# Weight stream with a six-slot raw ring whose memory is shared with the low halves, beside a three-slot ring of high halves

A Trainium2 kernel in raw Bass, reviewed for correctness before it was run.

## The reference

~~~python
import jax, jax.numpy as jnp
from jax import lax
import numpy as np
D_MODEL = 1024
BATCH = 1
SEQ = 256
DEPTH = 2
HEAD_DIM = 64
GROUP_HEADS = 4
GROUP_WIDTH = GROUP_HEADS * HEAD_DIM
N_GROUPS = 4
MIX_WIDTH = N_GROUPS * GROUP_WIDTH
ROPE_THETA = 10000.0
EPS = 1e-6
Q_BLOCK = 128
NEG = -1e30
MLA_Q_RANK = 192
MLA_KV_RANK = 128
MLA_NOPE = 64
MLA_ROPE = 32
MLA_V = 64
MLA_QK = MLA_NOPE + MLA_ROPE
SWA_KV_HEADS = 2
WINDOW = 128
MOBA_BLOCK = 256
MOBA_TOPK = 3
D_FF = 2816
CONV_WIDTH = 3
PLE_DIM = 256
SB_COLS = 3 * GROUP_WIDTH
MLA_COLS = MLA_Q_RANK + MLA_KV_RANK + MLA_ROPE
SWA_COLS = GROUP_WIDTH + 2 * SWA_KV_HEADS * HEAD_DIM
MOBA_COLS = 3 * GROUP_WIDTH
OFF_SB = 0
OFF_MLA = OFF_SB + SB_COLS
OFF_SWA = OFF_MLA + MLA_COLS
OFF_MOBA = OFF_SWA + SWA_COLS
N_IN = OFF_MOBA + MOBA_COLS
kernel_name = 'hybrid_parallel_head_groups_block'
def rms_norm(x, g):
    xf = x.astype(jnp.float32)
    y = xf * lax.rsqrt(jnp.mean(xf * xf, axis=-1, keepdims=True) + EPS)
    return (y * g.astype(jnp.float32)).astype(x.dtype)
def rope(x, pos):
    half = x.shape[-1] // 2
    inv = ROPE_THETA ** (-jnp.arange(half, dtype=jnp.float32) / half)
    ang = pos.astype(jnp.float32)[..., None] * inv
    cos = jnp.cos(ang)[:, :, None, :]
    sin = jnp.sin(ang)[:, :, None, :]
    xf = x.astype(jnp.float32)
    x1, x2 = xf[..., :half], xf[..., half:]
    return jnp.concatenate([x1 * cos - x2 * sin, x2 * cos + x1 * sin], axis=-1).astype(x.dtype)
def map_query_blocks(fn, q):
    B, S, H, d = q.shape
    nq = S // Q_BLOCK
    qb = q.reshape(B, nq, Q_BLOCK, H, d).transpose(1, 0, 2, 3, 4)
    out = lax.map(fn, (qb, jnp.arange(nq)))
    return out.transpose(1, 0, 2, 3, 4).reshape(B, S, H, out.shape[-1])
def stick_breaking_attn(q, k, v):
    S = q.shape[1]
    scale = q.shape[-1] ** -0.5
    kpos = jnp.arange(S)
    def block(args):
        qb, i = args
        qpos = i * Q_BLOCK + jnp.arange(Q_BLOCK)
        z = jnp.einsum('bqhd,bshd->bhqs', qb, k, preferred_element_type=jnp.float32) * scale
        mask = kpos[None, :] < qpos[:, None]
        log_beta = jax.nn.log_sigmoid(z)
        log_keep = jnp.where(mask, jax.nn.log_sigmoid(-z), 0.0)
        shifted = jnp.concatenate([log_keep[..., 1:], jnp.zeros_like(log_keep[..., :1])], axis=-1)
        tail = lax.cumsum(shifted, axis=3, reverse=True)
        w = jnp.where(mask, jnp.exp(log_beta + tail), 0.0).astype(v.dtype)
        return jnp.einsum('bhqs,bshd->bqhd', w, v)
    return map_query_blocks(block, q)
def causal_softmax_attn(q, k, v):
    S = q.shape[1]
    scale = q.shape[-1] ** -0.5
    kpos = jnp.arange(S)
    def block(args):
        qb, i = args
        qpos = i * Q_BLOCK + jnp.arange(Q_BLOCK)
        s = jnp.einsum('bqhd,bshd->bhqs', qb, k, preferred_element_type=jnp.float32) * scale
        s = jnp.where(kpos[None, :] <= qpos[:, None], s, NEG)
        pr = jax.nn.softmax(s, axis=-1).astype(v.dtype)
        return jnp.einsum('bhqs,bshd->bqhd', pr, v)
    return map_query_blocks(block, q)
def sliding_window_sink_attn(q, k, v, sinks):
    B, S, Hq, d = q.shape
    Hkv = k.shape[2]
    G = Hq // Hkv
    nb = S // WINDOW
    scale = d ** -0.5
    qb = q.reshape(B, nb, WINDOW, Hkv, G, d)
    kb = k.reshape(B, nb, WINDOW, Hkv, d)
    vb = v.reshape(B, nb, WINDOW, Hkv, d)
    pad = ((0, 0), (1, 0), (0, 0), (0, 0), (0, 0))
    kcat = jnp.concatenate([jnp.pad(kb, pad)[:, :-1], kb], axis=2)
    vcat = jnp.concatenate([jnp.pad(vb, pad)[:, :-1], vb], axis=2)
    s = jnp.einsum('bnqkgd,bnskd->bnkgqs', qb, kcat, preferred_element_type=jnp.float32) * scale
    qi = jnp.arange(WINDOW)[:, None] + WINDOW
    si = jnp.arange(2 * WINDOW)[None, :]
    band = (si <= qi) & (qi - si < WINDOW)
    has_prev = (jnp.arange(nb)[:, None, None] > 0) | (si[None] >= WINDOW)
    mask = band[None] & has_prev
    s = jnp.where(mask[None, :, None, None], s, NEG)
    sink = sinks.astype(jnp.float32).reshape(Hkv, G)[None, None, :, :, None, None]
    sink = jnp.broadcast_to(sink, s.shape[:-1] + (1,))
    pr = jax.nn.softmax(jnp.concatenate([s, sink], axis=-1), axis=-1)[..., :-1].astype(v.dtype)
    o = jnp.einsum('bnkgqs,bnskd->bnqkgd', pr, vcat)
    return o.reshape(B, S, Hq, d)
def moba_attn(q, k, v):
    B, S, H, d = q.shape
    nblk = -(-S // MOBA_BLOCK)
    s_pad = nblk * MOBA_BLOCK
    padw = ((0, 0), (0, s_pad - S), (0, 0), (0, 0))
    kblk = jnp.pad(k, padw).reshape(B, nblk, MOBA_BLOCK, H, d).transpose(0, 3, 1, 2, 4)
    vblk = jnp.pad(v, padw).reshape(B, nblk, MOBA_BLOCK, H, d).transpose(0, 3, 1, 2, 4)
    kmean = jnp.mean(kblk.astype(jnp.float32), axis=3)
    top = min(MOBA_TOPK, nblk)
    scale = d ** -0.5
    b_idx = jnp.arange(B)[:, None, None, None]
    h_idx = jnp.arange(H)[None, :, None, None]
    blk_ids = jnp.arange(nblk)
    def block(args):
        qb, i = args
        qh = qb.transpose(0, 2, 1, 3)
        own = (i * Q_BLOCK) // MOBA_BLOCK
        qpos = i * Q_BLOCK + jnp.arange(Q_BLOCK)
        gate = jnp.einsum('bhqd,bhnd->bhqn', qh.astype(jnp.float32), kmean)
        gate = jnp.where(blk_ids < own, gate, NEG)
        _, top_idx = lax.top_k(gate, top)
        valid = jnp.arange(top) < own
        ksel = kblk[b_idx, h_idx, top_idx]
        vsel = vblk[b_idx, h_idx, top_idx]
        s_sel = jnp.einsum('bhqd,bhqjsd->bhqjs', qh, ksel, preferred_element_type=jnp.float32) * scale
        s_sel = jnp.where(valid[:, None], s_sel, NEG)
        k_own = lax.dynamic_index_in_dim(kblk, own, axis=2, keepdims=False)
        v_own = lax.dynamic_index_in_dim(vblk, own, axis=2, keepdims=False)
        s_own = jnp.einsum('bhqd,bhsd->bhqs', qh, k_own, preferred_element_type=jnp.float32) * scale
        own_pos = own * MOBA_BLOCK + jnp.arange(MOBA_BLOCK)
        s_own = jnp.where(own_pos[None, :] <= qpos[:, None], s_own, NEG)
        n_sel = top * MOBA_BLOCK
        logits = jnp.concatenate([s_sel.reshape(B, H, Q_BLOCK, n_sel), s_own], axis=-1)
        pr = jax.nn.softmax(logits, axis=-1).astype(v.dtype)
        p_sel = pr[..., :n_sel].reshape(B, H, Q_BLOCK, top, MOBA_BLOCK)
        o = (jnp.einsum('bhqjs,bhqjsd->bhqd', p_sel, vsel)
             + jnp.einsum('bhqs,bhsd->bhqd', pr[..., n_sel:], v_own))
        return o.transpose(0, 2, 1, 3)
    return map_query_blocks(block, q)
def causal_depthwise_conv(u, w, b):
    C = u.shape[-1]
    y = lax.conv_general_dilated(u, w[:, None, :].astype(u.dtype), window_strides=(1,),
                                 padding=[(CONV_WIDTH - 1, 0)],
                                 dimension_numbers=('NWC', 'WIO', 'NWC'),
                                 feature_group_count=C)
    return y + b.astype(u.dtype)
def setup_inputs(seed: int = 0) -> dict:
    key = jax.random.key(seed)
    ks = jax.random.split(key, 32)
    f32 = jnp.float32
    def nrm(k, shape, fan_in):
        return jax.random.normal(k, shape, f32) * (fan_in ** -0.5)
    def gain(k, shape):
        return 1.0 + 0.05 * jax.random.normal(k, shape, f32)
    L = DEPTH
    return {
        'x': jax.random.normal(ks[0], (BATCH, SEQ, D_MODEL), f32),
        'p': jax.random.normal(ks[1], (DEPTH, BATCH, SEQ, PLE_DIM), f32),
        'positions': jnp.tile(jnp.arange(SEQ, dtype=jnp.int32)[None, :], (BATCH, 1)),
        'attn_norm': gain(ks[2], (L, D_MODEL)),
        'w_in': nrm(ks[3], (L, D_MODEL, N_IN), D_MODEL),
        'mla_q_norm': gain(ks[4], (L, MLA_Q_RANK)),
        'mla_w_uq': nrm(ks[5], (L, MLA_Q_RANK, GROUP_HEADS * MLA_QK), MLA_Q_RANK),
        'mla_kv_norm': gain(ks[6], (L, MLA_KV_RANK)),
        'mla_w_ukv': nrm(ks[7], (L, MLA_KV_RANK, GROUP_HEADS * (MLA_NOPE + MLA_V)), MLA_KV_RANK),
        'mla_q_gain': gain(ks[8], (L, MLA_QK)),
        'mla_k_gain': gain(ks[9], (L, MLA_QK)),
        'swa_q_gain': gain(ks[10], (L, HEAD_DIM)),
        'swa_k_gain': gain(ks[11], (L, HEAD_DIM)),
        'swa_sinks': 0.5 * jax.random.normal(ks[12], (L, GROUP_HEADS), f32),
        'moba_q_gain': gain(ks[13], (L, HEAD_DIM)),
        'moba_k_gain': gain(ks[14], (L, HEAD_DIM)),
        'group_norm': gain(ks[15], (L, MIX_WIDTH)),
        'w_o': nrm(ks[16], (L, MIX_WIDTH, D_MODEL), MIX_WIDTH * 2 * DEPTH),
        'ffn_norm': gain(ks[17], (L, D_MODEL)),
        'w_up': nrm(ks[18], (L, D_MODEL, 2 * D_FF), D_MODEL),
        'conv_w': nrm(ks[19], (L, CONV_WIDTH, 2 * D_FF), CONV_WIDTH),
        'conv_b': 0.01 * jax.random.normal(ks[20], (L, 2 * D_FF), f32),
        'w_down': nrm(ks[21], (L, D_FF, D_MODEL), D_FF * 2 * DEPTH),
        'ple_proj': nrm(ks[22], (L, PLE_DIM, D_MODEL), PLE_DIM * 2 * DEPTH),
        'ple_gate': nrm(ks[23], (L, D_MODEL, D_MODEL), D_MODEL),
    }
def reference(x, p, positions, attn_norm, w_in, mla_q_norm, mla_w_uq, mla_kv_norm, mla_w_ukv,
              mla_q_gain, mla_k_gain, swa_q_gain, swa_k_gain, swa_sinks, moba_q_gain, moba_k_gain,
              group_norm, w_o, ffn_norm, w_up, conv_w, conv_b, w_down, ple_proj, ple_gate):
    B, S, _ = x.shape
    H = GROUP_HEADS
    for i in range(DEPTH):
        h = rms_norm(x, attn_norm[i])
        proj = h @ w_in[i]
        sb = proj[..., OFF_SB:OFF_SB + SB_COLS].reshape(B, S, 3, H, HEAD_DIM)
        o_a = stick_breaking_attn(sb[:, :, 0], sb[:, :, 1], sb[:, :, 2])
        mla = proj[..., OFF_MLA:OFF_MLA + MLA_COLS]
        c_q = rms_norm(mla[..., :MLA_Q_RANK], mla_q_norm[i])
        c_kv = rms_norm(mla[..., MLA_Q_RANK:MLA_Q_RANK + MLA_KV_RANK], mla_kv_norm[i])
        k_pe = mla[..., MLA_Q_RANK + MLA_KV_RANK:]
        q_m = (c_q @ mla_w_uq[i]).reshape(B, S, H, MLA_QK)
        kv_m = (c_kv @ mla_w_ukv[i]).reshape(B, S, H, MLA_NOPE + MLA_V)
        k_m = jnp.concatenate([kv_m[..., :MLA_NOPE],
                               jnp.broadcast_to(k_pe[:, :, None, :], (B, S, H, MLA_ROPE))], axis=-1)
        v_m = kv_m[..., MLA_NOPE:]
        q_m = rms_norm(q_m, mla_q_gain[i])
        k_m = rms_norm(k_m, mla_k_gain[i])
        q_m = jnp.concatenate([q_m[..., :MLA_NOPE], rope(q_m[..., MLA_NOPE:], positions)], axis=-1)
        k_m = jnp.concatenate([k_m[..., :MLA_NOPE], rope(k_m[..., MLA_NOPE:], positions)], axis=-1)
        o_b = causal_softmax_attn(q_m, k_m, v_m)
        swa = proj[..., OFF_SWA:OFF_SWA + SWA_COLS]
        kvw = SWA_KV_HEADS * HEAD_DIM
        q_c = swa[..., :GROUP_WIDTH].reshape(B, S, H, HEAD_DIM)
        k_c = swa[..., GROUP_WIDTH:GROUP_WIDTH + kvw].reshape(B, S, SWA_KV_HEADS, HEAD_DIM)
        v_c = swa[..., GROUP_WIDTH + kvw:].reshape(B, S, SWA_KV_HEADS, HEAD_DIM)
        q_c = rope(rms_norm(q_c, swa_q_gain[i]), positions)
        k_c = rope(rms_norm(k_c, swa_k_gain[i]), positions)
        o_c = sliding_window_sink_attn(q_c, k_c, v_c, swa_sinks[i])
        mb = proj[..., OFF_MOBA:OFF_MOBA + MOBA_COLS].reshape(B, S, 3, H, HEAD_DIM)
        q_d = rope(rms_norm(mb[:, :, 0], moba_q_gain[i]), positions)
        k_d = rope(rms_norm(mb[:, :, 1], moba_k_gain[i]), positions)
        o_d = moba_attn(q_d, k_d, mb[:, :, 2])
        groups = jnp.stack([o_a.reshape(B, S, GROUP_WIDTH), o_b.reshape(B, S, GROUP_WIDTH),
                            o_c.reshape(B, S, GROUP_WIDTH), o_d.reshape(B, S, GROUP_WIDTH)], axis=2)
        groups = rms_norm(groups, group_norm[i].reshape(N_GROUPS, GROUP_WIDTH))
        x = x + groups.reshape(B, S, MIX_WIDTH) @ w_o[i]
        h = rms_norm(x, ffn_norm[i])
        u = causal_depthwise_conv(h @ w_up[i], conv_w[i], conv_b[i])
        x = x + (jax.nn.silu(u[..., :D_FF]) * u[..., D_FF:]) @ w_down[i]
        x = x + (p[i] @ ple_proj[i]) * jax.nn.sigmoid(x @ ple_gate[i])
    return x
_drawn_inputs = setup_inputs
def setup_inputs(seed=0):
    import zlib
    import numpy as np
    out = dict(_drawn_inputs(seed))
    spreads = {}
    factors = {'mla_q_norm': 4.667,
     'mla_q_gain': 4.278,
     'mla_k_gain': 4.526,
     'swa_q_gain': 4.066,
     'swa_k_gain': 4.485,
     'swa_sinks': 64.0,
     'moba_q_gain': 4.8,
     'moba_k_gain': 4.567,
     'conv_b': 8.0}
    for name, (base, spread) in spreads.items():
        noise = np.random.default_rng([zlib.crc32(name.encode()), seed]).standard_normal(out[name].shape)
        drawn = base * np.exp(spread * noise) if base else spread * noise
        out[name] = __import__('jax').numpy.asarray(drawn.astype(out[name].dtype))
    for name, factor in factors.items():
        out[name] = (out[name] * factor).astype(out[name].dtype)
    return out
~~~

## The kernel before

This version passed the check below.

Parts that the change does not touch are left out, as marked.

~~~python
from contextlib import ExitStack
import numpy as np
import concourse.bass as bass
from concourse import mybir
F32 = mybir.dt.float32
F32R = mybir.dt.float32r
BF16 = mybir.dt.bfloat16
I32 = mybir.dt.int32
ALU = mybir.AluOpType
ACT = mybir.ActivationFunctionType
AX = mybir.AxisListType
P = 128
D = 1024
SEQ = 256
DEPTH = 2
TT = SEQ // P
KT = D // P
H = 4
HD = 64
GW = H * HD
ROPE_THETA = 10000.0
EPS = 1e-6
NEG = -1e30
QR, KVR = 192, 128
NOPE, PE_DIM = 64, 32
QK = NOPE + PE_DIM
DFF = 2816
FT = DFF // P
PLE = 256
OFF_SB, OFF_MLA = 0, 3 * GW
OFF_SWA = OFF_MLA + QR + KVR + PE_DIM
OFF_MOBA = OFF_SWA + GW + 2 * 2 * HD
MLA_COLS = QR + KVR + PE_DIM
SB, MLA, SWA, MOBA = range(4)
G_ATTN, G_FFN, G_GROUP = 0, D, 2 * D
S_SWAQ, S_SWAK, S_MOBAQ, S_MOBAK = 0, 64, 128, 192
S_MLAQ, S_MLAK = 256, 256 + QK
S_QN = S_MLAK + QK
S_KVN = S_QN + QR
S_SINK = S_KVN + KVR
S_ALL = S_SINK + H
RING = 3
(M_MLA_A, M_MLA_B, M_SB_Q, M_SB_K, M_SB_V, M_MOBA_Q, M_MOBA_K, M_SWA_Q, M_SWA_KV, M_MOBA_V
 ) = range(10)
WIN_PARTS = [(OFF_MLA, MLA_COLS, 0, KT // 2), (OFF_MLA, MLA_COLS, KT // 2, KT // 2),
             (OFF_SB, 256, 0, KT), (OFF_SB + 256, 256, 0, KT), (OFF_SB + 512, 256, 0, KT),
             (OFF_MOBA, 256, 0, KT), (OFF_MOBA + 256, 256, 0, KT),
             (OFF_SWA, 256, 0, KT), (OFF_SWA + 256, 256, 0, KT), (OFF_MOBA + 512, 256, 0, KT)]
WO_ROWS = [(0, 2), (2, 2), (6, 1), (7, 1), (4, 2)]
GATE_ROWS = [(0, 1), (1, 2), (3, 1), (4, 2), (6, 2)]
U_WO = len(WIN_PARTS)
U_FFN = U_WO + len(WO_ROWS)
WHOLE = U_FFN
STEPS = FT // 2
LOOP_FROM = 3
LOOPS = (STEPS - LOOP_FROM) // 2
U_LOOP = U_FFN + 2 + 3 * (LOOP_FROM - 1)
U_AFTER = U_LOOP + 6 * LOOPS
U_PROJ = U_AFTER
U_DOWN = U_PROJ + 1
U_GATE = U_DOWN + 1
UNITS = U_GATE + len(GATE_ROWS)
SPLIT = UNITS - WHOLE
assert UNITS % RING == 0 and LOOPS * 2 + LOOP_FROM == STEPS and WHOLE % RING == 0
MAGIC = 1.5 * 2.0 ** 23
TWO_PI = [6.28125, 0.0019353071693331003, 1.0253691153482577e-11]
SLOT = 2048
COLS = ([n * w for _, w, _, n in WIN_PARTS] + [n * D for _, n in WO_ROWS]
        + [SLOT] * (U_GATE - U_FFN) + [n * D for _, n in GATE_ROWS])
assert len(COLS) == UNITS and max(COLS) == SLOT
def unit_gate(s):
    return U_FFN + 3 * s - (1 if s else 0)
_at = [0]
# ... lines 74 to 76 left out
ST_X = _cols(8)
ST_L = _cols(8)
ST_PE = _cols(2)
ST_M = _cols(32)
ST_B = _cols(32)
ST_S = _cols(24)
RS_MLA, RS_MOBA, RS_SWA = _cols(8), _cols(8), _cols(8)
MX = _cols(8)
NB = _cols(8)
SNK = _cols(8)
DENS = [_cols(8) for _ in range(3)]
RDEN = _cols(8)
ST_G = _cols(16)
ST_ALL = _at[0]
GROUP_ORDER = [SB, MLA, MOBA, SWA]
PER_LAYER = {
# ... lines 93 to 100 left out
    "sb_log": 3, "sb_soft": 3, "sb_minus": 3, "sb_probs": 3, "groups_T": 4, "mix_ready": 4,
    "wo_done": 3, "x_mid": 4, "tap2": 4 * STEPS, "tap1": 4 * STEPS, "conv_done": 4 * STEPS,
    "silu": STEPS, "prod": STEPS, "g_high": STEPS, "g_low": STEPS, "p_T": 1, "pT_high": 1,
    "pT_low": 1, "down_done": 3, "x_mlp": 4, "gate_ready": 3, "sigmoid": 4, "ple_term": 4,
    "x_done": 4, "tables": 1, "sg_landed": 16, "uq_landed": 16, "uq2_landed": 16,
    "ukv_landed": 16, "conv_landed": 16, "p_landed": 16, "ng_landed": 16, "gain_landed": 16,
}
PAIRED = (0, 2, 1, 3)
GROUPED = (0, 1, 2, 3)
PART_BANKS = (5, 4, 6)
PART_COLS = (slice(512, 1024), slice(0, 512), slice(1024, 1536))
PARTS = 3
# ... lines 113 to 115 left out
    heads = order[part:part + 2]
    return slice(H + heads[0], H + heads[1] + 1, heads[1] - heads[0])
def build(nc, x_in, p_in, positions, w_in, w_uq, w_ukv, norm_gains, small_gains, w_o, w_up,
          conv_rows, w_down, ple_proj, ple_gate, out):
    with ExitStack() as ctx:
        def sb(name, shape, dt=F32):
            return ctx.enter_context(nc.sbuf_tensor(name, shape, dt))
        def sem(name):
            return ctx.enter_context(nc.semaphore(name))
        raw = sb("raw", [P, RING, SLOT])
        wh = sb("wh", [P, RING, SLOT], F32R)
        wl = sb("wl", [P, RING, SLOT], F32R)
        x = sb("x", [P, TT, D])
        hn = sb("hn", [P, TT, D])
        hT = sb("hT", [P, KT, SEQ])
        hT_h = sb("hT_h", [P, KT, SEQ], F32R)
        hT_l = sb("hT_l", [P, KT, SEQ], F32R)
        gT_h = sb("gT_h", [P, 2, 2, SEQ], F32R)
        gT_l = sb("gT_l", [P, 2, 2, SEQ], F32R)
        pT_h = sb("pT_h", [P, 2, SEQ], F32R)
        pT_l = sb("pT_l", [P, 2, SEQ], F32R)
# ... lines 137 to 174 left out
        ps = ctx.enter_context(nc.psum_tensor("ps", [P, 8, 512], F32))
        mk = qkT_moba[:].rearrange("p k n -> p (k n)")[:, 0:TT * H * QK].rearrange(
            "p (t h n) -> p t h n", t=TT, h=H)
        mq = lat[:, 0:768].rearrange("p (t h n) -> p t h n", t=TT, h=H)
        cT = lat[:, 768:1536].rearrange("p (k n) -> p k n", k=3)
        mkv = pr[:, 0].rearrange("p t (h n) -> p t h n", h=H)
        sb_e, sb_sp = pb, pt
        cv = [pb[:, 0:1024].rearrange("p (a n) -> p a n", a=4),
              pt[:, 0:1024].rearrange("p (a n) -> p a n", a=4)]
        tmp2 = tmp[:].rearrange("p (t n) -> p t n", t=TT)
        raw_landed = [sem(f"raw_landed{n}") for n in range(RING)]
        h_made = sem("h_made")
        l_made = sem("l_made")
        w_used = sem("w_used")
        x_landed = [sem(f"x_landed{t}") for t in range(TT)]
        pos_landed = sem("pos_landed")
        out_landed = sem("out_landed")
        consts_made = sem("consts_made")
        rope_step, rope_arg, rope_sin = sem("rope_step"), sem("rope_arg"), sem("rope_sin")
        rope_done = sem("rope_done")
        dve_step, pool_step = sem("dve_step"), sem("pool_step")
        F = {name: sem(name) for name in PER_LAYER}
        block = ctx.enter_context(nc.Block())
        def before(layer):
            return {name: layer * count for name, count in PER_LAYER.items()}
        def quarter(i):
# ... lines 201 to 204 left out
        def per_head(ap, width):
            return ap.unsqueeze(2).broadcast_to([P, ap.shape[1], width])
        def unit_done(eng, layer, u, turn=0):
            eng.wait_ge(w_used, turn * 6 + (layer * UNITS + u + 1 + RING))
        def split_count(layer, u):
            return layer * SPLIT + max(u + 1 - WHOLE, 0)
        @block.sync
        def _(sp):
            for t in range(TT):
                sp.dma_start(x[:, t, :], x_in[0, t * P:(t + 1) * P, :]).then_inc(x_landed[t], 16)
            for layer in range(DEPTH):
                base = before(layer)
                def load(src, u, turn=0):
                    slot, k = u % RING, src.shape[1]
                    before = u - RING
                    if 0 <= before < WHOLE:
                        sp.wait_ge(w_used, layer * UNITS + (before + 1 + RING))
                    elif before >= WHOLE:
                        sp.wait_ge(l_made, turn * 6 + split_count(layer, before))
                    elif layer:
                        sp.wait_ge(l_made, split_count(layer - 1, before + UNITS))
                    sp.dma_start(raw[:, slot, 0:COLS[u]].rearrange("p (k n) -> p k n", k=k),
                                 src).then_inc(raw_landed[slot], 16)
                def rows(w, k, n):
                    return w[layer][k * P:(k + n) * P, :].rearrange("(k p) n -> p k n", p=P)
                def load_up(s, half, u, turn=0):
                    w = w_up[layer].rearrange("(k p) n -> p k n", p=P)
                    load(w[:, :, bass.ds(s * 256 + half * DFF, 256)], u, turn)
                def load_down(s, u, turn=0):
                    load(w_down[layer][bass.ds(s * 256, 256), :].rearrange(
                        "(k p) n -> p k n", p=P), u, turn)
                for u, (c, w, k, n) in enumerate(WIN_PARTS):
                    load(rows(w_in, k, n)[:, :, c:c + w], u)
                for n, (k, m) in enumerate(WO_ROWS):
                    load(rows(w_o, k, m), U_WO + n)
                for s in range(LOOP_FROM):
                    for half in range(2):
                        load_up(s, half, unit_gate(s) + half)
                    if s:
                        load_down(s - 1, unit_gate(s) + 2)
                with sp.Fori(0, LOOPS) as turn:
                    for j in range(2):
                        u = unit_gate(LOOP_FROM + j)
                        for half in range(2):
                            load_up(turn * 2 + (LOOP_FROM + j), half, u + half, turn)
                        load_down(turn * 2 + (LOOP_FROM + j - 1), u + 2, turn)
                load(rows(ple_proj, 0, 2), U_PROJ)
                load_down(STEPS - 1, U_DOWN)
                for n, (k, m) in enumerate(GATE_ROWS):
                    load(rows(ple_gate, k, m), U_GATE + n)
            for i in range(4):
                t, c = quarter(i)
                sp.wait_ge(F["x_done"], 4 * (DEPTH - 1) + i + 1)
                sp.dma_start(out[0, t * P:(t + 1) * P, c], x[:, t, c]).then_inc(out_landed, 16)
            sp.wait_ge(out_landed, 16 * 4)
        @block.gpsimd
        def _(pool):
            for t, v in ((neg_half, -0.5), (ident, 0.0), (causal, 0.0), (above, 0.0),
                         (neg_tri, -1.0), (neg_ones, -1.0)):
                pool.memset(t[:], v).then_inc(consts_made, 1)
            for j in range(HD // 2):
                freq = float(np.float32(ROPE_THETA ** (-2.0 * j / HD)))
                last = pool.memset(inv_freq[:, j:j + 1], freq)
            last.then_inc(consts_made, 1)
            pool.wait_ge(consts_made, 7)
            for t, op, fill, sign in ((ident, ALU.not_equal, 1.0, 1), (causal, ALU.is_ge, NEG, 1),
                                      (above, ALU.is_gt, NEG, -1), (neg_tri, ALU.is_ge, 0.0, 1)):
                pool.affine_select(out=t[:], in_=t[:], compare_op=op, fill=fill, base=0,
                                   pattern=[[-sign, P]], channel_multiplier=sign
                                   ).then_inc(consts_made, 1)
            pool.wait_ge(consts_made, 8)
            pool.tensor_copy(ident_b[:], ident[:]).then_inc(consts_made, 1)
            steps = [0]
            def chained(ins):
                steps[0] += 1
                ins.then_inc(pool_step, 1)
                pool.wait_ge(pool_step, steps[0])
            def mean(a, n, width):
                return pool.tensor_scalar(stat(a, n), stat(a, n), 1.0 / width, EPS, ALU.mult,
                                          ALU.add)
            def inverse_root(a, n):
                return pool.tensor_tensor(stat(a + n, n), stat(a, n), neg_half[:, 0:n], ALU.pow)
            for layer in range(DEPTH):
                base = before(layer)
                def low(u, turn=0):
                    slot, n = u % RING, COLS[u]
                    pool.wait_ge(h_made, turn * 6 + split_count(layer, u))
                    pool.wait_ge(w_used, turn * 6 + (layer * UNITS + u + 1))
                    pool.tensor_tensor(wl[:, slot, 0:n], raw[:, slot, 0:n],
                                       wh[:, slot, 0:n].bitcast(F32), ALU.subtract
                                       ).then_inc(l_made, 1)
                def x_root(n):
                    pool.wait_ge(F["x_squared"], base["x_squared"] + 4 * n + 4)
                    chained(pool.tensor_tensor(stat(ST_X + 4, TT), stat(ST_X, TT),
                                               stat(ST_X + 2, TT), ALU.add))
                    chained(mean(ST_X + 4, TT, D))
                    inverse_root(ST_X + 4, TT).then_inc(F["roots"], 1)
                def group_root(n):
                    pool.wait_ge(F["group_sq"], base["group_sq"] + TT * (n + 1))
                    chained(mean(ST_G + 4 * n, TT, GW))
                    inverse_root(ST_G + 4 * n, TT).then_inc(F["roots"], 1)
                def query_scale(rs, r, width):
                    pool.tensor_scalar(stat(rs, 8).rearrange("p (t h) -> p t h", t=TT), r,
                                       width ** -0.5, 0.0, ALU.mult, ALU.add
                                       ).then_inc(F["roots"], 1)
                def heads_root(a, kh, rs, n):
                    m = TT * (H + kh)
                    pool.wait_ge(F["sums_ready"], base["sums_ready"] + n)
                    chained(mean(a, m, HD))
                    chained(inverse_root(a, m))
# ... lines 315 to 317 left out
                def make_tables():
                    for i, c in enumerate((S_SWAQ, S_SWAK, S_MOBAQ, S_MOBAK)):
                        def gain(a, n):
                            return sg[:, a:a + n].unsqueeze(1).broadcast_to([P, TT, n])
                        for o, table, g in (
                                (gc[:, i], rope_c[:], gain(c, HD)),
                                (gs[:, i, :, 0:32], rope_s[:, :, 0:32], gain(c + 32, 32)),
                                (gs[:, i, :, 32:64], rope_s[:, :, 32:64], gain(c, 32))):
                            last = pool.tensor_tensor(o, table, g, ALU.mult)
                    last.then_inc(F["tables"], 1)
                if layer == 0:
                    pool.wait_ge(F["sg_landed"], base["sg_landed"] + 16)
                    pool.wait_ge(rope_done, 1)
                    make_tables()
                pool.wait_ge(F["sums_ready"], base["sums_ready"] + 1)
                mean(ST_L, 2, QR)
                chained(mean(ST_L + 2, 2, KVR))
                inverse_root(ST_L, 4).then_inc(F["roots"], 1)
                pool.wait_ge(F["sums_ready"], base["sums_ready"] + 2)
                ssk = stat(ST_M + 8, 8).rearrange("p (t h) -> p t h", t=TT)
                chained(pool.tensor_tensor(ssk, ssk, stat(ST_PE, 2).unsqueeze(2)
                                           .broadcast_to([P, TT, H]), ALU.add))
                chained(mean(ST_M, 16, QK))
# ... lines 341 to 349 left out
                for u in range(U_FFN + 2, U_LOOP):
                    low(u)
                with pool.Fori(0, LOOPS) as turn:
                    for u in range(U_LOOP, U_LOOP + 6):
                        low(u, turn)
                for u in range(U_AFTER, UNITS):
                    low(u)
                if layer + 1 < DEPTH:
                    pool.wait_ge(F["sg_landed"], 16 * (layer + 2))
                    make_tables()
        @block.scalar
        def _(act):
# ... lines 362 to 375 left out
                t, c = quarter(i)
                return act.activation(hn[:, t, c], x[:, t, c], ACT.Square,
                                      accum_out=stat(ST_X + i))
            for i in (0, 2, 1, 3):
                act.wait_ge(x_landed[i % 2], 16)
                x_square(i).then_inc(F["x_squared"], 1)
            for layer in range(DEPTH):
                base = before(layer)
                def high(u, turn=0):
                    slot, n = u % RING, COLS[u]
                    act.wait_ge(raw_landed[slot],
                                (turn * (6 // RING) + (layer * (UNITS // RING) + u // RING + 1)) * 16)
                    act.wait_ge(w_used, turn * 6 + (layer * UNITS + u + 1))
                    act.activation(wh[:, slot, 0:n], raw[:, slot, 0:n], ACT.Copy
                                   ).then_inc(h_made, 1)
                def x_high(n, bank):
                    for k in range(4):
                        half, t = divmod(k, 2)
                        act.wait_ge(F["xT_ready"], base["xT_ready"] + n + 4 + k + 1)
                        act.activation(hT_h[:, 4 * half:4 * half + 4, t * P:(t + 1) * P],
                                       ps[:, bank + k, :].rearrange("p (k n) -> p k n", k=4),
                                       ACT.Copy).then_inc(F["xT_high"], 1)
                def copied(dst, src, ready, n, done, **kw):
                    if ready == "unit":
                        unit_done(act, layer, n)
                    else:
                        act.wait_ge(F[ready], base[ready] + n)
                    act.activation(dst, src, ACT.Copy, **kw).then_inc(F[done], 1)
                def exps(g, rs, den, order=PAIRED):
                    if g:
# ... lines 406 to 434 left out
                for half in range(2):
                    act.wait_ge(F["xT_ready"], base["xT_ready"] + 2 * half + 1)
                    act.activation(hT[:, 4 * half:4 * half + 4, 0:P],
                                   ps[:, 4 + 2 * half, :].rearrange("p (k n) -> p k n", k=4),
                                   ACT.Copy).then_inc(F["hT_act"], 1)
                if layer == 0:
                    act.wait_ge(rope_arg, 1)
# ... lines 442 to 444 left out
                for t in range(TT):
                    copied(pr[:, 0, t, 0:MLA_COLS], ps[:, t, 0:MLA_COLS], "unit", M_MLA_B,
                           "pr_ready")
                for t in range(TT):
# ... lines 449 to 451 left out
                copied(qkT_sb[:, 0:2, :], ps[:, 2, :].rearrange("p (k n) -> p k n", k=2),
                       "unit", M_SB_Q, "sbT_ready", scale=HD ** -0.5)
                for t in range(TT):
                    copied(cT[:, :, t * P:(t + 1) * P],
                           ps[:, 4 + t, 0:384].rearrange("p (k n) -> p k n", k=3),
                           "lat_T", 1 + t, "cT_ready")
                copied(qkT_sb[:, 2:4, :], ps[:, 3, :].rearrange("p (k n) -> p k n", k=2),
                       "unit", M_SB_K, "sbT_ready")
                act.dma_start(p_sb[:], p_in[layer, 0].rearrange("(t p) n -> p t n", p=P)
                              ).then_inc(F["p_landed"], 16)
# ... lines 462 to 542 left out
                group_squares(3)
                high(15)
                group_mix(3)
                act.wait_ge(F["p_T"], base["p_T"] + 1)
                act.activation(pT_h[:], ps[:, 4, :].rearrange("p (k n) -> p k n", k=2), ACT.Copy
                               ).then_inc(F["pT_high"], 1)
                high(16)
                act.wait_ge(F["groups_T"], base["groups_T"] + 4)
                for i in range(4):
# ... lines 552 to 556 left out
                def mlp(s, par, this, u, turn=0):
                    bank = 4 + 2 * par
                    high(u, turn)
                    high(u + 1, turn)
                    if not (isinstance(s, int) and s < 2):
                        act.wait_ge(F["g_low"], base["g_low"] + s - 1)
                    for half in range(2):
# ... lines 564 to 573 left out
                    act.wait_ge(F["prod"], base["prod"] + s + 1)
                    if not (isinstance(s, int) and s < 2):
                        unit_done(act, layer, this - 1, turn)
                    act.activation(gT_h[:, par], cv[par][:, 0:2, :], ACT.Copy
                                   ).then_inc(F["g_high"], 1)
                    high(u + 2, turn)
                act.wait_ge(F["conv_ready"], base["conv_ready"] + 1)
                for s in range(LOOP_FROM):
                    mlp(s, s % 2, unit_gate(s), unit_gate(s + 1))
                with act.Fori(0, LOOPS) as turn:
                    for j in range(2):
                        s = LOOP_FROM + j
                        mlp(turn * 2 + s, s % 2, unit_gate(s), unit_gate(s + 1), turn)
                high(U_GATE + 1)
                x_high(4, 0)
                for n in range(2, len(GATE_ROWS)):
                    high(U_GATE + n)
                for b in range(4):
                    t, c = quarter(b)
                    if b < 3:
                        act.wait_ge(F["gate_ready"], base["gate_ready"] + b + 1)
                    else:
                        unit_done(act, layer, UNITS - 1)
                    act.activation(hn[:, t, c], ps[:, b, :], ACT.Sigmoid
                                   ).then_inc(F["sigmoid"], 1)
# ... lines 599 to 601 left out
                        x_square(i).then_inc(F["x_squared"], 1)
        @block.tensor
        def _(pe):
            pe.sem_inc(w_used, RING)
            pe.wait_ge(consts_made, 12)
            for layer in range(DEPTH):
                base = before(layer)
                def unit(u, turn=0):
                    if u < WHOLE:
                        pe.wait_ge(raw_landed[u % RING],
                                   (layer * (UNITS // RING) + u // RING + 1) * 16)
                    else:
                        pe.wait_ge(l_made, turn * 6 + split_count(layer, u))
                    return u % RING
                def split_product(dst, a_h, a_l, b_h, b_l, start, stop):
                    pe.matmul(dst, a_h, b_h, start=start, stop=False, skip_group_check=True)
                    pe.matmul(dst, a_h, b_l, start=False, stop=False, skip_group_check=True)
                    return pe.matmul(dst, a_l, b_h, start=False, stop=stop,
                                     skip_group_check=True)
                def project(u, banks, col, quarters=None):
                    slot, (_, w, k0, n) = unit(u), WIN_PARTS[u]
                    for t in range(TT):
                        if quarters is not None:
                            pe.wait_ge(F[("hT_act", "hT_dve")[t]], base[("hT_act", "hT_dve")[t]] + quarters + 1)
                        for i in range(n):
                            mm = pe.matmul(ps[:, banks[t], col:col + w],
                                           hT[:, k0 + i, t * P:(t + 1) * P],
                                           raw[:, slot, i * w:(i + 1) * w], start=k0 + i == 0,
                                           stop=k0 + i == KT - 1, skip_group_check=True)
                    mm.then_inc(w_used, 1)
                def project_T(u, bank):
                    slot = unit(u)
                    for j in range(2):
                        for k in range(KT):
                            c = k * 256 + j * P
                            mm = pe.matmul(ps[:, bank, j * 256:(j + 1) * 256],
                                           raw[:, slot, c:c + P], hT[:, k, :], start=k == 0,
                                           stop=k == KT - 1, skip_group_check=True)
                    mm.then_inc(w_used, 1)
                def x_T(src, bank, ready):
                    for k in range(4):
                        half, t = divmod(k, 2)
                        pe.wait_ge(F[ready[0]], base[ready[0]] + ready[1] + k + 1)
                        for j in range(4):
                            c = (4 * half + j) * P
                            mm = pe.transpose(ps[:, bank + k, j * P:(j + 1) * P],
                                              src[:, t, c:c + P], ident[:])
                        mm.then_inc(F["xT_ready"], 1)
                def wide(u, n, k0, act_h, act_l, first, last, banks=0, name=None, turn=0,
                         split=None, order=range(4), free=None):
                    slot = unit(u, turn)
                    for i, b in enumerate(order):
                        half, t = divmod(b, 2)
                        if free and i == free[0]:
                            pe.wait_ge(F[free[1]], base[free[1]] + free[2])
                        tok = slice(t * P, (t + 1) * P)
                        if split is not None:
                            pe.wait_ge(F["xT_low"], base["xT_low"] + split + max(b + 1, 2))
                        for k in range(n):
                            c = slice(k * D + half * 512, k * D + half * 512 + 512)
                            mm = split_product(ps[:, banks + b, :],
                                               act_h[:, k0 + k, tok], act_l[:, k0 + k, tok],
                                               wh[:, slot, c], wl[:, slot, c],
                                               first and k == 0, last and k == n - 1)
                        if i < 3 and name:
                            mm.then_inc(F[name], 1)
                    mm.then_inc(w_used, 1)
                def scores(g, q, k, prev_mask, order=PAIRED):
                    def tile_0(heads):
                        for h in heads:
                            o = ps[:, 4, h * P:(h + 1) * P]
                            pe.matmul(o, q(h)[:, 0:P], k(h)[:, 0:P], start=(h == 0), stop=False,
# ... lines 674 to 773 left out
                def mla_T(t):
                    for a, src in ((0, mq), (1, mk)):
                        for h in range(H):
                            mm = pe.transpose(ps[0:QK, a, h * P:(h + 1) * P], src[:, t, h, :],
                                              ident[:])
                    mm.then_inc(F["mla_T"], 1)
# ... lines 780 to 816 left out
                    for k in range(2):
                        for t in range(TT):
                            mm = pe.transpose(
                                ps[:, 7, k * 256 + t * P:k * 256 + (t + 1) * P],
                                hn[:, t, g * GW + k * P:g * GW + (k + 1) * P], ident[:])
                    mm.then_inc(F["groups_T"], 1)
                def project_out(n, between=None, free=None):
                    k0, m = WO_ROWS[n]
                    last = n == len(WO_ROWS) - 1
                    slot = unit(U_WO + n)
                    for b in range(4):
                        half, t = divmod(b, 2)
                        if between and b == between[0]:
                            between[1]()
                        if free and b == free[0]:
                            pe.wait_ge(F[free[1]], base[free[1]] + free[2])
                        for k in range(m):
                            c = k * D + half * 512
                            mm = pe.matmul(ps[:, b, :], hT[:, k0 + k, t * P:(t + 1) * P],
                                           raw[:, slot, c:c + 512], start=n == 0 and k == 0,
                                           stop=last and k == m - 1, skip_group_check=True)
                        if last and b < 3:
                            mm.then_inc(F["wo_done"], 1)
                    mm.then_inc(w_used, 1)
                pe.wait_ge(F["mT_ready"], base["mT_ready"] + 4)
                scores(0, lambda h: mT[0:QK, 0, h, :], lambda h: mT[0:QK, 1, h, :], None)
# ... lines 843 to 883 left out
                        mm = pe.transpose(ps[:, 4, k * 256 + t * P:k * 256 + (t + 1) * P],
                                          p_sb[:, t, k * P:(k + 1) * P], ident[:])
                mm.then_inc(F["p_T"], 1)
                pe.wait_ge(F["mix_ready"], base["mix_ready"] + 4)
                project_out(4)
                pe.wait_ge(F["pT_low"], base["pT_low"] + 1)
                x_T(hn, 4, ("hn_ready", 4))
                def up(s, par, u, turn=0, first=False):
                    for half in range(2):
                        slot = unit(u + half, turn)
                        if half == 0:
                            if not (isinstance(s, int) and s < 1):
                                pe.wait_ge(F["conv_done"], base["conv_done"] + (s - 1) * 4)
                        for j in range(2):
                            for k in range(KT):
                                c = slice(k * 256 + j * P, k * 256 + (j + 1) * P)
                                if first and half == 0 and j == 0 and k % 4 == 0:
                                    pe.wait_ge(F["xT_low"], base["xT_low"] + 2 + k // 2)
                                mm = split_product(
                                    ps[:, 4 + 2 * par + half, j * 256:(j + 1) * 256],
                                    wh[:, slot, c], wl[:, slot, c], hT_h[:, k, :], hT_l[:, k, :],
                                    k == 0, k == KT - 1)
                        mm.then_inc(w_used, 1)
                def down(s, par, u, first=False, last=False, turn=0):
                    pe.wait_ge(F["g_low"], base["g_low"] + s + 1)
                    if first:
                        pe.wait_ge(F["x_mid"], base["x_mid"] + 4)
                    wide(u, 2, 0, gT_h[:, par], gT_l[:, par], first, last,
                         name="down_done" if last else None, turn=turn)
                up(0, 0, unit_gate(0), first=True)
                for s in range(1, LOOP_FROM):
                    up(s, s % 2, unit_gate(s))
                    down(s - 1, (s - 1) % 2, unit_gate(s) + 2, first=(s == 1))
                with pe.Fori(0, LOOPS) as turn:
                    for j in range(2):
                        s = LOOP_FROM + j
                        up(turn * 2 + s, s % 2, unit_gate(s), turn)
                        down(turn * 2 + (s - 1), (s - 1) % 2, unit_gate(s) + 2, turn=turn)
                pe.wait_ge(F["conv_done"], base["conv_done"] + 4 * (STEPS - 1))
                wide(U_PROJ, 2, 0, pT_h, pT_l, True, True, banks=4, order=(2, 3, 0, 1),
                     free=(2, "conv_done", 4 * STEPS))
                down(STEPS - 1, 0, U_DOWN, last=True)
                x_T(x, 0, ("x_mlp", 0))
                for n, (k, m) in enumerate(GATE_ROWS):
                    last = n == len(GATE_ROWS) - 1
                    wide(U_GATE + n, m, k, hT_h, hT_l, n == 0, last,
                         name="gate_ready" if last else None, split=4 if n == 0 else None)
        @block.vector
        def _(dve):
# ... lines 933 to 972 left out
            for layer in range(DEPTH):
# ... lines 974 to 981 left out
                def x_low(n, bank):
                    for k in range(4):
# ... lines 984 to 986 left out
                        tt(hT_l[o], ps[:, bank + k, :].rearrange("p (k n) -> p k n", k=4),
                           hT_h[o].bitcast(F32), ALU.subtract).then_inc(F["xT_low"], 1)
                def rotate(i, c, n):
                    w = HD // 2
# ... lines 991 to 1027 left out
                def row_max(g, rs, order=PAIRED, sinks=None):
                    if g:
                        dve.wait_ge(F["probs_ready"], base["probs_ready"] + 8 * g)
                    for part in range(PARTS):
# ... lines 1032 to 1047 left out
                        ts(col(NB), col(MX), -1.0, None, ALU.mult
                           ).then_inc(F["softmax_bias"], 1)
                        tt(col(SNK), sink, col(MX), ALU.subtract).then_inc(F["sink_arg"], 1)
                def probs_out(g):
                    dve.wait_ge(F["pv_ready"], base["pv_ready"] + g + 1)
# ... lines 1053 to 1089 left out
                sums_made(last, 1)
                def rope32(o, src, scratch, shape):
                    full, half = [*shape, PE_DIM], [*shape, 16]
                    def table(a, c, w):
# ... lines 1094 to 1185 left out
                tt(pT_l[:], ps[:, 4, :].rearrange("p (k n) -> p k n", k=2), pT_h[:].bitcast(F32),
                   ALU.subtract).then_inc(F["pT_low"], 1)
                def add_to_x(name, unit, done):
                    for b in range(4):
                        t, c = quarter(b)
# ... lines 1191 to 1199 left out
                def mlp(s, par):
                    bank = 4 + 2 * par
                    for tap, name, before in ((1, "tap1", "tap2"), (0, "conv_done", "tap1")):
                        d = 2 - tap
                        for i in range(4):
                            half, j = divmod(i, 2)
                            f = bass.ds(s * 2 + (half * FT + j), 1)
                            o = cv[par][:, i, d:SEQ]
                            dve.wait_ge(F[before], base[before] + s * 4 + (2 * half + 2 if tap else i + 1))
                            stt(o, ps[:, bank + half, j * 256:j * 256 + SEQ - d],
                                conv[:, tap, f], o, ALU.mult, ALU.add).then_inc(F[name], 1)
# ... lines 1211 to 1232 left out
def kernel(x, p, positions, attn_norm, w_in, mla_q_norm, mla_w_uq, mla_kv_norm, mla_w_ukv,
# ... lines 1234 to 1252 left out
    args = [nc.dram_tensor(k, v.shape, mybir.dt.from_np(v.dtype), kind="ExternalInput").ap()
            for k, v in arrays.items()]
    out = nc.dram_tensor("out", (1, SEQ, D), F32, kind="ExternalOutput").ap()
# ... lines 1256 to 1259 left out
~~~

## The change

The weight loads should run further ahead of the matmuls without using more SBUF. The raw ring grows from three slots to `DEEP = 6`. The low half of a split weight is written over the raw copy it comes from, because `raw` and `wl` are given the same addresses, while `wh` keeps three slots. Each load then waits only until the tensor engine has finished the unit that last held its slot, and the separate wait on `w_used` in `low` is dropped.

~~~diff
--- before.py
+++ after.py
@@ -39,8 +39,9 @@
 S_KVN = S_QN + QR
 S_SINK = S_KVN + KVR
 S_ALL = S_SINK + H
 RING = 3
+DEEP = 6
 (M_MLA_A, M_MLA_B, M_SB_Q, M_SB_K, M_SB_V, M_MOBA_Q, M_MOBA_K, M_SWA_Q, M_SWA_KV, M_MOBA_V
  ) = range(10)
 WIN_PARTS = [(OFF_MLA, MLA_COLS, 0, KT // 2), (OFF_MLA, MLA_COLS, KT // 2, KT // 2),
              (OFF_SB, 256, 0, KT), (OFF_SB + 256, 256, 0, KT), (OFF_SB + 512, 256, 0, KT),
@@ -60,9 +61,9 @@
 U_DOWN = U_PROJ + 1
 U_GATE = U_DOWN + 1
 UNITS = U_GATE + len(GATE_ROWS)
 SPLIT = UNITS - WHOLE
-assert UNITS % RING == 0 and LOOPS * 2 + LOOP_FROM == STEPS and WHOLE % RING == 0
+assert UNITS % DEEP == 0 and LOOPS * 2 + LOOP_FROM == STEPS and WHOLE % RING == 0
 MAGIC = 1.5 * 2.0 ** 23
 TWO_PI = [6.28125, 0.0019353071693331003, 1.0253691153482577e-11]
 SLOT = 2048
 COLS = ([n * w for _, w, _, n in WIN_PARTS] + [n * D for _, n in WO_ROWS]
@@ -121,11 +122,12 @@
         def sb(name, shape, dt=F32):
             return ctx.enter_context(nc.sbuf_tensor(name, shape, dt))
         def sem(name):
             return ctx.enter_context(nc.semaphore(name))
-        raw = sb("raw", [P, RING, SLOT])
+        with nc.sbuf_tensor("raw", [P, DEEP, SLOT], F32) as raw:
+            pass
+        wl = sb("wl", [P, DEEP, SLOT], F32R)
         wh = sb("wh", [P, RING, SLOT], F32R)
-        wl = sb("wl", [P, RING, SLOT], F32R)
         x = sb("x", [P, TT, D])
         hn = sb("hn", [P, TT, D])
         hT = sb("hT", [P, KT, SEQ])
         hT_h = sb("hT_h", [P, KT, SEQ], F32R)
@@ -181,9 +183,9 @@
         sb_e, sb_sp = pb, pt
         cv = [pb[:, 0:1024].rearrange("p (a n) -> p a n", a=4),
               pt[:, 0:1024].rearrange("p (a n) -> p a n", a=4)]
         tmp2 = tmp[:].rearrange("p (t n) -> p t n", t=TT)
-        raw_landed = [sem(f"raw_landed{n}") for n in range(RING)]
+        raw_landed = [sem(f"raw_landed{n}") for n in range(DEEP)]
         h_made = sem("h_made")
         l_made = sem("l_made")
         w_used = sem("w_used")
         x_landed = [sem(f"x_landed{t}") for t in range(TT)]
@@ -214,16 +216,11 @@
                 sp.dma_start(x[:, t, :], x_in[0, t * P:(t + 1) * P, :]).then_inc(x_landed[t], 16)
             for layer in range(DEPTH):
                 base = before(layer)
                 def load(src, u, turn=0):
-                    slot, k = u % RING, src.shape[1]
-                    before = u - RING
-                    if 0 <= before < WHOLE:
-                        sp.wait_ge(w_used, layer * UNITS + (before + 1 + RING))
-                    elif before >= WHOLE:
-                        sp.wait_ge(l_made, turn * 6 + split_count(layer, before))
-                    elif layer:
-                        sp.wait_ge(l_made, split_count(layer - 1, before + UNITS))
+                    slot, k = u % DEEP, src.shape[1]
+                    if layer or u >= DEEP:
+                        sp.wait_ge(w_used, turn * 6 + (layer * UNITS + u - DEEP + 1 + RING))
                     sp.dma_start(raw[:, slot, 0:COLS[u]].rearrange("p (k n) -> p k n", k=k),
                                  src).then_inc(raw_landed[slot], 16)
                 def rows(w, k, n):
                     return w[layer][k * P:(k + n) * P, :].rearrange("(k p) n -> p k n", p=P)
@@ -286,13 +283,12 @@
                 return pool.tensor_tensor(stat(a + n, n), stat(a, n), neg_half[:, 0:n], ALU.pow)
             for layer in range(DEPTH):
                 base = before(layer)
                 def low(u, turn=0):
-                    slot, n = u % RING, COLS[u]
+                    slot, n = u % DEEP, COLS[u]
                     pool.wait_ge(h_made, turn * 6 + split_count(layer, u))
-                    pool.wait_ge(w_used, turn * 6 + (layer * UNITS + u + 1))
                     pool.tensor_tensor(wl[:, slot, 0:n], raw[:, slot, 0:n],
-                                       wh[:, slot, 0:n].bitcast(F32), ALU.subtract
+                                       wh[:, u % RING, 0:n].bitcast(F32), ALU.subtract
                                        ).then_inc(l_made, 1)
                 def x_root(n):
                     pool.wait_ge(F["x_squared"], base["x_squared"] + 4 * n + 4)
                     chained(pool.tensor_tensor(stat(ST_X + 4, TT), stat(ST_X, TT),
@@ -381,13 +377,13 @@
                 x_square(i).then_inc(F["x_squared"], 1)
             for layer in range(DEPTH):
                 base = before(layer)
                 def high(u, turn=0):
-                    slot, n = u % RING, COLS[u]
+                    slot, n = u % DEEP, COLS[u]
                     act.wait_ge(raw_landed[slot],
-                                (turn * (6 // RING) + (layer * (UNITS // RING) + u // RING + 1)) * 16)
+                                (turn * (6 // DEEP) + (layer * (UNITS // DEEP) + u // DEEP + 1)) * 16)
                     act.wait_ge(w_used, turn * 6 + (layer * UNITS + u + 1))
-                    act.activation(wh[:, slot, 0:n], raw[:, slot, 0:n], ACT.Copy
+                    act.activation(wh[:, u % RING, 0:n], raw[:, slot, 0:n], ACT.Copy
                                    ).then_inc(h_made, 1)
                 def x_high(n, bank):
                     for k in range(4):
                         half, t = divmod(k, 2)
@@ -607,20 +603,20 @@
             for layer in range(DEPTH):
                 base = before(layer)
                 def unit(u, turn=0):
                     if u < WHOLE:
-                        pe.wait_ge(raw_landed[u % RING],
-                                   (layer * (UNITS // RING) + u // RING + 1) * 16)
+                        pe.wait_ge(raw_landed[u % DEEP],
+                                   (layer * (UNITS // DEEP) + u // DEEP + 1) * 16)
                     else:
                         pe.wait_ge(l_made, turn * 6 + split_count(layer, u))
-                    return u % RING
+                    return u % DEEP, u % RING
                 def split_product(dst, a_h, a_l, b_h, b_l, start, stop):
                     pe.matmul(dst, a_h, b_h, start=start, stop=False, skip_group_check=True)
                     pe.matmul(dst, a_h, b_l, start=False, stop=False, skip_group_check=True)
                     return pe.matmul(dst, a_l, b_h, start=False, stop=stop,
                                      skip_group_check=True)
                 def project(u, banks, col, quarters=None):
-                    slot, (_, w, k0, n) = unit(u), WIN_PARTS[u]
+                    (slot, _), (_, w, k0, n) = unit(u), WIN_PARTS[u]
                     for t in range(TT):
                         if quarters is not None:
                             pe.wait_ge(F[("hT_act", "hT_dve")[t]], base[("hT_act", "hT_dve")[t]] + quarters + 1)
                         for i in range(n):
@@ -629,9 +625,9 @@
                                            raw[:, slot, i * w:(i + 1) * w], start=k0 + i == 0,
                                            stop=k0 + i == KT - 1, skip_group_check=True)
                     mm.then_inc(w_used, 1)
                 def project_T(u, bank):
-                    slot = unit(u)
+                    slot, _ = unit(u)
                     for j in range(2):
                         for k in range(KT):
                             c = k * 256 + j * P
                             mm = pe.matmul(ps[:, bank, j * 256:(j + 1) * 256],
@@ -648,9 +644,9 @@
                                               src[:, t, c:c + P], ident[:])
                         mm.then_inc(F["xT_ready"], 1)
                 def wide(u, n, k0, act_h, act_l, first, last, banks=0, name=None, turn=0,
                          split=None, order=range(4), free=None):
-                    slot = unit(u, turn)
+                    slot, high = unit(u, turn)
                     for i, b in enumerate(order):
                         half, t = divmod(b, 2)
                         if free and i == free[0]:
                             pe.wait_ge(F[free[1]], base[free[1]] + free[2])
@@ -660,9 +656,9 @@
                         for k in range(n):
                             c = slice(k * D + half * 512, k * D + half * 512 + 512)
                             mm = split_product(ps[:, banks + b, :],
                                                act_h[:, k0 + k, tok], act_l[:, k0 + k, tok],
-                                               wh[:, slot, c], wl[:, slot, c],
+                                               wh[:, high, c], wl[:, slot, c],
                                                first and k == 0, last and k == n - 1)
                         if i < 3 and name:
                             mm.then_inc(F[name], 1)
                     mm.then_inc(w_used, 1)
@@ -822,9 +818,9 @@
                     mm.then_inc(F["groups_T"], 1)
                 def project_out(n, between=None, free=None):
                     k0, m = WO_ROWS[n]
                     last = n == len(WO_ROWS) - 1
-                    slot = unit(U_WO + n)
+                    slot, _ = unit(U_WO + n)
                     for b in range(4):
                         half, t = divmod(b, 2)
                         if between and b == between[0]:
                             between[1]()
@@ -889,9 +885,9 @@
                 pe.wait_ge(F["pT_low"], base["pT_low"] + 1)
                 x_T(hn, 4, ("hn_ready", 4))
                 def up(s, par, u, turn=0, first=False):
                     for half in range(2):
-                        slot = unit(u + half, turn)
+                        slot, high = unit(u + half, turn)
                         if half == 0:
                             if not (isinstance(s, int) and s < 1):
                                 pe.wait_ge(F["conv_done"], base["conv_done"] + (s - 1) * 4)
                         for j in range(2):
@@ -900,9 +896,9 @@
                                 if first and half == 0 and j == 0 and k % 4 == 0:
                                     pe.wait_ge(F["xT_low"], base["xT_low"] + 2 + k // 2)
                                 mm = split_product(
                                     ps[:, 4 + 2 * par + half, j * 256:(j + 1) * 256],
-                                    wh[:, slot, c], wl[:, slot, c], hT_h[:, k, :], hT_l[:, k, :],
+                                    wh[:, high, c], wl[:, slot, c], hT_h[:, k, :], hT_l[:, k, :],
                                     k == 0, k == KT - 1)
                         mm.then_inc(w_used, 1)
                 def down(s, par, u, first=False, last=False, turn=0):
                     pe.wait_ge(F["g_low"], base["g_low"] + s + 1)
~~~

## The check

The check is the build for the chip, then a run in the instruction-level simulator with its race detector on. The run must end, and the outputs must be finite and agree with the reference within bounds. The ways it can end:

A. it passes
B. a data race: two accesses to the same memory (SBUF, PSUM or DRAM) that nothing orders, a PSUM bank conflict among them
C. a semaphore race: a wait that different increments can meet, or an increment or clear that is not ordered with a wait and can change what the wait sees
D. deadlock or hang: instructions wait on each other for ever, whether the build finds the cycle, the simulator stops, or the run times out
E. NaN or inf turns up in an output or on the way
F. wrong values: finite, but they differ from the reference by more than the check allows
G. a read of memory that was never written or still holds another tile's data, or an access out of bounds
H. the build refuses the kernel: no space, an operand or instruction that the hardware rules do not allow, or a check of the builder such as low-precision accumulation
I. the chip stops the program with an error

## The review, before the run

**Allocation.** `raw` is entered and left before `wl` is allocated. Both are `[P, DEEP, SLOT]` with 4-byte elements, so stack allocation places them at one address. Space per partition is 48 + 24 = 72 KiB, against 24 × 3 = 72 KiB before. Later tensors keep their room. Three more semaphores are small beside the 256 on the core, of which some are reserved.

**Unit numbers.** `U_FFN` = 15, `U_LOOP` = 23, `U_AFTER` = 47, `U_GATE` = 49, `UNITS` = 54. Since 54 divides by 6 and by 3, both rings restart at slot 0 in layer 1. A loop turn covers six units, so the fixed `u % DEEP` and `u % RING` hold on every turn.

**Loads into raw/wl.** Load `u` waits for `w_used` at `turn * 6 + (layer * UNITS + u - DEEP + 1 + RING)`.
- PE starts `w_used` at 3 and adds one per unit, so this value means unit `u-6` is finished.
- Layer 1, unit 0 waits for 52, which is 49 units used, the last being unit 48 in slot 0. This is correct.
- For a split unit, that PE increment follows `l_made`, which follows `h_made`. It therefore covers the ACT read of `raw`, the Pool read and write, and the PE reads of `wl`.
- For a whole unit it covers the PE reads of `raw`.

**Landing counts.** Each slot takes nine loads per layer, matching `UNITS // DEEP`. ACT's loop units 26 to 31 use slots 2, 3, 4, 5, 0, 1 with `u // DEEP` of 4, 4, 4, 4, 5, 5, and each turn adds one. On turn 3, unit 31 stands for 49: slot 1, 5 + 3 = 8 = 49 // 6. Load `u+6` is issued only after unit `u` is used, so two DMAs never share a slot semaphore in flight. That meets the Trainium skill's "DMA: Bandwidth & Descriptors" rule of one semaphore per in-flight slot.

**In-place subtraction.** `low` reads `raw[:, slot]` and writes the same bytes through `wl`, element for element. ACT finishes reading `raw` before `h_made` rises, so the overwrite cannot overtake `high`. PE reads `wl` only after `l_made`.

**The removed wait in `low`.** It used to protect a three-slot `wl` from the PE reads of `u-3`. That unit now lies in another slot. The reuse of unit `u-6`'s slot is ordered through `w_used`, the load, `raw_landed`, ACT and `h_made`.

**wh.** `high` still waits for `w_used >= ... + u + 1`, which is unit `u-3` used, before it writes `wh[:, u % RING]`. `low`, `wide` and `up` index `wh` with the three-slot number and `wl` with the six-slot number.

**Deadlock.** The old split wait on `l_made` for `u-3` already implied unit `u-6` used, through the old `low`. The old whole-unit wait was on `u-3` used. The new load waits are weaker, and removing a Pool wait adds no cycle. `high` still runs once per unit in order: 15, 16, 17 to 49 in the steps, then 50 to 53.

**Return shape of `unit`.** `project`, `project_T`, `wide`, `project_out` and `up` all unpack the pair.

**Reads and numerics.** Every read of `raw` or `wl` follows a write through the same handle over `COLS[u]` columns. Operand dtypes are as before, and `wl` is still written as F32R. The arithmetic is unchanged.

**Least trust.** The place is `with nc.sbuf_tensor("raw", ...) as raw: pass`. A handle is used after its scope, under a second tensor with another dtype. A builder check on freed handles or on F32R producers could object, although `wl`'s only visible writer produces F32R. A hidden scratch use of `wl` during attention would now collide with loads; the visible views use `lat`, `pr`, `pb`, `pt`, `tmp` and `qkT_moba` instead.

Chances: A 86%, B 4%, C 1%, D 2%, E 0.5%, F 2%, G 1%, H 3%, I 0.5%.

Forecast: A

## The result

The version read memory that it had not written, or went out of bounds.

~~~text
RuntimeError: Attempt to read data for sbuf tensor raw (id: 6) accessed memory that's potentially conflicting with
  - wl (line 123, 
~~~

## The repair

A later version passed the same check. Against the failing version:

~~~diff
--- before.py
+++ after.py
@@ -42,19 +42,19 @@
 RING = 3
 DEEP = 6
 (M_MLA_A, M_MLA_B, M_SB_Q, M_SB_K, M_SB_V, M_MOBA_Q, M_MOBA_K, M_SWA_Q, M_SWA_KV, M_MOBA_V
  ) = range(10)
 WIN_PARTS = [(OFF_MLA, MLA_COLS, 0, KT // 2), (OFF_MLA, MLA_COLS, KT // 2, KT // 2),
              (OFF_SB, 256, 0, KT), (OFF_SB + 256, 256, 0, KT), (OFF_SB + 512, 256, 0, KT),
              (OFF_MOBA, 256, 0, KT), (OFF_MOBA + 256, 256, 0, KT),
              (OFF_SWA, 256, 0, KT), (OFF_SWA + 256, 256, 0, KT), (OFF_MOBA + 512, 256, 0, KT)]
 WO_ROWS = [(0, 2), (2, 2), (6, 1), (7, 1), (4, 2)]
-GATE_ROWS = [(0, 1), (1, 2), (3, 1), (4, 2), (6, 2)]
+GATE_ROWS = [(0, 2), (2, 2), (4, 2), (6, 1), (7, 1)]
 U_WO = len(WIN_PARTS)
 U_FFN = U_WO + len(WO_ROWS)
 WHOLE = U_FFN
 STEPS = FT // 2
 LOOP_FROM = 3
 LOOPS = (STEPS - LOOP_FROM) // 2
 U_LOOP = U_FFN + 2 + 3 * (LOOP_FROM - 1)
 U_AFTER = U_LOOP + 6 * LOOPS
 U_PROJ = U_AFTER
~~~

## Why

The fault is a read wider than the load, in the last loop turn on the scalar engine. Before the change it was tolerated. Sharing memory between `raw` and `wl` made it an error.

**The width comes from the wrong unit.** `high` computes `slot, n = u % DEEP, COLS[u]` in Python. Inside `act.Fori`, `u` is therefore a turn-0 unit number on every turn. The call is `mlp(turn * 2 + s, s % 2, unit_gate(s), unit_gate(s + 1), turn)`, and `mlp` ends with `high(u + 2, turn)`.

- For j = 1, `s` = 4 and `u` = `unit_gate(5)` = 15 + 15 - 1 = 29, so the last call is `high(31, turn)`.
- A turn covers six units and `LOOPS` = (11 - 3) // 2 = 4. On turn 3 the unit is 31 + 18 = 49, which is `U_GATE`.
- The slot is right: 31 % 6 = 49 % 6 = 1. The wait values are right as well.
- The width is not. `COLS[31]` = `SLOT` = 2048, but `GATE_ROWS[0]` = (0, 1) gives `COLS[49]` = 1024.

**Order of events in slot 1, layer 0.**
1. Unit 43 is loaded through `raw` over 2048 columns. `high` reads it.
2. `low` for unit 43 (turn-0 number 25, turn 3) writes all 2048 columns through `wl`.
3. PE uses unit 43 and raises `w_used`. The load of unit 49 then writes columns 0 to 1023 through `raw`.
4. `high(31, turn)` on turn 3 reads `raw[:, slot, 0:n]` with n = 2048. Columns 1024 to 2047 still belong to `wl`.

This matches the message: a read for `raw` reached memory "potentially conflicting with" `wl`.

**Why the version before passed.** There `raw` had memory of its own, and every earlier write to it came through `raw`. The extra 1024 columns were stale weights of unit 46, the previous holder of three-slot ring position 1, and no other tensor owned them.

**The repair.** The whole diff is `GATE_ROWS`. What cures the fault is its first entry, now (0, 2). It makes `COLS[49]` 2048, so unit 49's load fills exactly what the loop's `high` reads. This removes the over-wide read; the checker is not merely silenced.

With the other entries changed as well, five units still cover the eight row blocks. The one-block units are now 52 and 53. `high(U_GATE + n)` for those is called outside the loop with its own number, so its width is right. `low` reaches unit 49 outside its loop, in `range(U_AFTER, UNITS)`, and its width was right in both versions.

The aliased allocation and the dropped `w_used` wait in `low` remain in the version that passed, so neither is enough to cause the refusal without the over-wide read. Layer 1's loads of 1408 columns over slots full of `wl` data also remain in the version that passed; `project` reads only those 1408.

**Not settled.** The message is cut short and names no instruction, so the trip comes from counting, supported by the one-line repair. Giving `high` the true width for unit 49, by peeling that call out of the loop, should also work. Not run.

## On a chip

From the code, it would do no harm to the results: the surplus half goes into `wh[:, 1, 1024:2048]`, while `low` and `wide` use only 1024 columns for unit 49, and `high` for unit 52 rewrites that slot over 2048 columns. The read is also ordered after unit 43's `low` and before the next load of the slot, through `w_used` and `raw_landed`. So only the checker objects, and the cost is 1024 columns of needless ScalarE work in each layer; no chip run is shown.

## The review in hindsight

The step that went wrong is: "Every read of `raw` or `wl` follows a write through the same handle over `COLS[u]` columns." It assumed that the reader's `u` and the loader's `u` are the same number. In the loop they are not.

The review had the needed pieces. It wrote "On turn 3, unit 31 stands for 49: slot 1, 5 + 3 = 8 = 49 // 6", and that `high` runs for units up to 49 "in the steps". It checked the slot and the semaphore value for that pair but not the third quantity indexed by `u`, the width `n`.

Comparing `COLS[31]` = 2048 with `COLS[49]` = `GATE_ROWS[0][1] * D` = 1024 shows the surplus before any run. The next question is who last wrote columns 1024 to 2047 of slot 1, and the answer is `low` for unit 43, through `wl`.

The place marked for least trust, the scope that closes before `wl` is allocated, is indeed what turned the surplus into an error. The reason given there, a builder check on freed handles or dtypes, was not the one, and G was put at 1%.

## What to carry to other kernels

When a loop body stands for many units through a turn-0 number, compare every quantity indexed by that number, width as well as slot and wait value, with the real unit on the last turn. Units at a loop's edge, where sizes change, are the ones to count out.

When a change makes two tensors share memory, look again at reads wider than the latest write. A surplus that only met its own tensor's old data before can now meet bytes that belong to the other tensor, and the simulator refuses the read even if the result is never used.
